# A change to a kernel

A Trainium2 kernel in Tile for eight cores. Each change is traced through the code before it is run; then its result is given, and at the end why.

## The inputs

From the reference program:

~~~python
D_MODEL = 1024
BATCH = 1
SEQ = 1024
DEPTH = 1
ML_H = 4
ML_HD = D_MODEL // 8
ML_W = ML_H * ML_HD
ML_CONV = 4
ML_CHUNK = 64
ATT_H = 8
ATT_KV = 2
ATT_HD = 64
ATT_W = ATT_H * ATT_HD
WINDOW = 128
ATT_BLOCK = WINDOW
ROPE_THETA = 10000.0
MIX_W = ML_W + ATT_W
IN_COLS = 4 * ML_W + 2 * ML_H + ATT_W + 2 * ATT_KV * ATT_HD
D_FF = 2816
FFN_CONV = 3
N_MOD = 6
RMS_EPS = 1e-6
kernel_name = "hybrid_mlstm_swa_convffn_layer"
_drawn_inputs = setup_float32
def setup_float32(seed: int = 0) -> dict:
    key = jax.random.key(0)
    ks = jax.random.split(key, 24)
    f32 = jnp.float32
    nrm = lambda k, shp, s: jax.random.normal(k, shp, f32) * s
    gain = lambda k, shp: 1.0 + 0.05 * jax.random.normal(k, shp, f32)
    L = DEPTH
    f_bias = jnp.linspace(3.0, 6.0, ML_H, dtype=f32)[None, :] + nrm(ks[7], (L, ML_H), 0.1)
    return {
        "x": nrm(ks[0], (BATCH, SEQ, D_MODEL), 1.0),
        "c": nrm(ks[1], (BATCH, D_MODEL), 1.0),
        "w_ada": nrm(ks[2], (L, D_MODEL, N_MOD * D_MODEL), 0.5 * D_MODEL ** -0.5),
        "b_ada": nrm(ks[3], (L, N_MOD * D_MODEL), 0.02),
        "pre_mix_g": gain(ks[4], (L, D_MODEL)),
        "w_in": nrm(ks[5], (L, D_MODEL, IN_COLS), D_MODEL ** -0.5),
        "ml_conv_w": nrm(ks[6], (L, ML_CONV, 2 * ML_W), ML_CONV ** -0.5),
        "ml_conv_b": nrm(ks[8], (L, 2 * ML_W), 0.02),
        "ml_i_b": nrm(ks[9], (L, ML_H), 0.1),
        "ml_f_b": f_bias,
        "ml_norm_g": gain(ks[10], (L, ML_H, ML_HD)),
        "attn_sinks": nrm(ks[11], (L, ATT_H), 1.0),
        "attn_norm_g": gain(ks[12], (L, ATT_W)),
        "w_out": nrm(ks[13], (L, MIX_W, D_MODEL), MIX_W ** -0.5),
        "post_mix_g": gain(ks[14], (L, D_MODEL)),
        "pre_ffn_g": gain(ks[15], (L, D_MODEL)),
        "w_up": nrm(ks[16], (L, D_MODEL, 2 * D_FF), D_MODEL ** -0.5),
        "ffn_conv_w": nrm(ks[17], (L, FFN_CONV, 2 * D_FF), FFN_CONV ** -0.5),
        "ffn_conv_b": nrm(ks[18], (L, 2 * D_FF), 0.02),
        "w_down": nrm(ks[19], (L, D_FF, D_MODEL), D_FF ** -0.5),
        "post_ffn_g": gain(ks[20], (L, D_MODEL)),
    }
def setup_float32(seed=0):
    import zlib
    import numpy as np
    out = dict(_drawn_inputs(seed))
    spreads = {}
    factors = {'pre_mix_g': 3.941,
     'ml_conv_b': 64.0,
     'ml_i_b': 200.0,
     'ml_norm_g': 7.908,
     'attn_sinks': 22.9,
     'attn_norm_g': 4.366,
     'post_mix_g': 4.058,
     'pre_ffn_g': 2.942,
     'ffn_conv_b': 7.449,
     'post_ffn_g': 4.208}
    for name, (base, spread) in spreads.items():
        noise = np.random.default_rng([zlib.crc32(name.encode()), seed]).standard_normal(out[name].shape)
        drawn = base * np.exp(spread * noise) if base else spread * noise
        out[name] = __import__('jax').numpy.asarray(drawn.astype(out[name].dtype))
    for name, factor in factors.items():
        out[name] = (out[name] * factor).astype(out[name].dtype)
    return out
def setup_inputs():
    return {k: jnp.asarray(v).astype(jnp.bfloat16) for k, v in setup_float32(0).items()}
~~~

## The kernel

This version passes the check below. Parts that the changes do not touch are left out, as marked.

~~~python
import math
import numpy as np
import ml_dtypes
import concourse.bass as bass
from concourse import mybir
from concourse.replica_groups import get_dma_mask_from_physical, logical_to_physical_core_id
BF = mybir.dt.bfloat16
F32 = mybir.dt.float32
I32 = mybir.dt.int32
ET = mybir.EngineType
OP = mybir.AluOpType
AF = mybir.ActivationFunctionType
AX = mybir.AxisListType
NEG = -1e30
EPS = 1e-6
LN_S = math.log(0.25 / math.sqrt(128.0))
def input_shard_spec():
    return {
        "w_down": (None, "hbm", None),
        "w_ada": (None, ("core_a", "core_b", "hbm"), None),
        "c": (None, ("core_a", "core_b", "hbm")),
    }
def _consts():
# ... lines 24 to 39 left out
    for b in range(8):
        kt[b, :, 0:128] = eye
        kt[b, :, 148:276] = rope[128 * b:128 * b + 128]
        kt[b, :, 276:404] = rope[128 * b + 128:128 * b + 256]
        am = np.where(ok & (kj >= 128) if b == 0 else ok, 0.0, NEG).astype(ml_dtypes.bfloat16)
        kt[b, :, 404:532] = am.view(np.float32)
        pc = kt[b, :, 128:148]
        pc[:, 0] = 1.0 if b > 0 else 0.0
        pc[:, 1] = 1.0 if b % 2 == 0 else 0.0
        for j in range(8):
            pc[:, 2 + j] = 1.0 if j < b else 0.0
            pc[:, 10 + j] = 0.0 if j < b else NEG
    return kt.reshape(1024, 532), bfc.astype(ml_dtypes.bfloat16)
def _peer(arm, r):
    ph = logical_to_physical_core_id(arm.logical - arm.logical % 8 + r, 0)
    me = int(arm) % 128
    return dict(pid=ph % 8, routing_id=arm.pa.rid, dma_engine_mask=get_dma_mask_from_physical(me, ph))
def _from(arm, r):
    ph = logical_to_physical_core_id(arm.logical - arm.logical % 8 + r, 0)
    return bin(get_dma_mask_from_physical(ph, int(arm) % 128)).count("1")
def kernel(tc, ins, outs):
# ... lines 61 to 65 left out
    V, S, G, T = nc.vector, nc.scalar, nc.gpsimd, nc.tensor
    dep = mybir.DependencyInfo(mybir.DependencyClass.Sync, mybir.DependencyReason.DATA)
    def x2d(n):
        a = ins[n]
        return a.rearrange("o a b -> (o a) b")
    with tc.sbuf_pool(name="sb", bufs=1) as sb, tc.psum_pool(name="ps", bufs=1) as ps:
        def st(shape, dt, name, tag=None):
            return sb.tile(shape, dt, name=name, tag=tag or name)
        def pt(shape=(128, 512), dt=F32, tag="b", bufs=4, name="pb"):
            return ps.tile(list(shape), dt, name=name, tag=tag, bufs=bufs)
        def rsqrt(y, x, bias, scale=1.0):
            t = sb.tile([128, 4], F32, name="lt", tag="lt", bufs=2)[:, 0:x.shape[1]]
            S.activation(t, x, AF.Ln, bias=bias, scale=scale)
            S.activation(y, t, AF.Exp, scale=-0.5)
        mod1 = st([128, 8, 16], F32, "mod1")
        mod2 = st([128, 8, 32], F32, "mod2")
        stall = st([128, 7, 532], BF, "stall")
        halo1 = st([128, 8, 2], BF, "halo1")
        halo2 = st([128, 8, 2], BF, "halo2")
        hxp = st([128, 8, 130], BF, "hxp")
        yr = st([128, 1024], BF, "yr")
        gath = st([128, 4, 7, 256], BF, "gath")
# ... lines 88 to 100 left out
        lnS = st([128, 1], F32, "lnS")
        hxo = st([128, 8, 130], BF, "hxo")
        vaug = st([128, 4, 129], BF, "vaug")
        va = st([128, 2, 2, 65], BF, "va")
# ... lines 105 to 109 left out
        V.memset(zr[:], 0.0)
        V.memset(hxo[:, :, 0:2], 0.0)
        V.memset(vaug[:, :, 128:129], 1.0)
        V.memset(va[:, :, :, 64:65], 1.0)
        for i in range(4):
            V.memset(Sx[i][:], 0.0)
        def ld(t, src, eng=None):
            return (eng or nc.sync).dma_start(out=t, in_=src)
        with tc.manual_schedule(engines={ET.PE, ET.Activation, ET.DVE, ET.Pool, ET.SP}), \
             tc.collective(replica_groups=[list(range(8))],
                           shared_outs=[mod1[:], mod2[:], stall[:], hxp[:], halo1[:], halo2[:], yr[:], gath[:]],
                           sems=11) as cx:
            s_m1, s_m2, s_st, s_h, s_halo, s_y, s_loc, *s_o = cx.sems
            A_ = nc.scalar
# ... lines 124 to 159 left out
            def bulk(t, src):
                d = ld(t, src)
                if len(chain) >= 3:
                    tc.add_manual_dep(d.ins, chain[-3].ins.name, dep, reason="pace")
                chain.append(d)
            wi = {}
            def load_wi(nm, lo, n):
                t = st([128, 8, n], BF, "wi_" + nm)
                wi[nm] = t
                for i in range(n // 256):
                    bulk(t[:, :, i * 256:(i + 1) * 256], win[:, :, lo + i * 256:lo + (i + 1) * 256])
            def load_main():
                load_wi("v", 1024, 512)
                for d in chain:
                    tc.add_manual_dep(d.ins, m1mm.ins.name, dep, reason="pace")
                ld(kt[:, 0:148], d_kt[bass.ds(pid * 128, 128), 0:148])
                load_wi("k", 512, 512)
                ld(kt[:, 148:532], d_kt[bass.ds(pid * 128, 128), 148:532])
                load_wi("kv", 2568, 256)
                load_wi("a", 2056, 512)
                load_wi("q", 0, 512)
            def load_main2():
                load_wi("o", 1536, 512)
                n0 = len(chain)
                for i in range(2):
                    bulk(wa2[:, i * 2048:(i + 1) * 2048], wada[:, 2048 + i * 2048:4096 + i * 2048])
                for m in smc:
                    tc.add_manual_dep(chain[n0].ins, m.ins.name, dep, reason="pace")
                for i in (2, 3, 0, 1):
                    bulk(wo[:, 2 * i:2 * i + 2, :], wov[:, 2 * i:2 * i + 2, :])
# ... lines 190 to 192 left out
            wupv = x2d("w_up").rearrange("(k p) n -> p k n", p=128)
            wu = {}
            def load_wu(j, tag):
                n = 256 if j < 5 else 128
                t = st([128, 8, 2, n], BF, f"wu{j}", tag)
                wu[j] = t
                for gv in range(2):
                    bulk(t[:, :, gv, :], wupv[:, :, bass.ds(cc_ * 1408 + gv * 2816 + j * 256, n)])
            wd = {}
            wdv = x2d("w_down").rearrange("(k p) n -> p k n", p=128)
            def load_wd(j, tag):
                n = 4 if j < 2 else 3
                t = st([128, 4, 1024], BF, f"wd{j}", tag)
                wd[j] = t
                for i in range(0, n, 2):
                    m = min(n, i + 2)
                    bulk(t[:, i:m, :], wdv[:, 4 * j + i:4 * j + m, :])
            pw = pt(tag="y")
            def fill(t, n):
                for _ in range(n):
                    T.matmul(t, warm[:, 0:128], warm[:], start=True, stop=True)
            def warmup(n):
                fill(pw[:], n)
            warmup(5)
            ce = st([128, 1], F32, "ce")
            S.activation(ce[:], cvec[:], AF.Exp, scale=-1.0)
            V.tensor_scalar_add(ce[:], ce[:], 1.0)
            V.reciprocal(ce[:], ce[:])
# ... lines 221 to 224 left out
            for j in range(16):
                mm = T.matmul(pm[:, j:j + 1], wa1[:, j * 128:(j + 1) * 128], cact[:], start=True, stop=True)
                m1mm = mm
            m1p = st([128, 16], F32, "m1p")
# ... lines 229 to 244 left out
            S.activation(junk[:], xh[:], AF.Square, accum_out=ssx[:, 0:1])
            pca = pt(dt=BF, shape=(128, 1024), tag="y")
            T.transpose(pca[:, 0:56], crA[:], ident[0:56, 0:56])
            cA = st([128, 56], F32, "cA")
# ... lines 249 to 253 left out
            def build_dq(tiles, eng):
                for i in tiles:
                    for tap in range(4):
                        c_ = tap * 8 + i
                        if eng is G:
                            G.tensor_tensor(dq[:, c_, :], ident, ccol[:, c_:c_ + 1].to_broadcast([128, 128]), OP.mult)
                        else:
                            V.tensor_scalar_mul(dq[:, c_, :], ident, ccol[:, c_:c_ + 1])
            AB1 = st([128, 16], F32, "AB1")
            V.tensor_reduce(AB1[:], mod1[:].rearrange("p r f -> p f r"), AX.X, OP.add)
            V.tensor_tensor(AB1[:], AB1[:], cA[:, 8:24], OP.add)
            V.scalar_tensor_tensor(AB1[:, 8:16], AB1[:, 8:16], 1.0, cA[:, 0:8], OP.add, OP.mult)
            phs = []
            def x_t(xs_):
                for k4 in range(2):
                    ph = pt(dt=BF, shape=(128, 1024))
                    for kk in range(4):
                        k = 4 * k4 + kk
                        T.transpose(ph[:, kk * 128:(kk + 1) * 128], xs_[:, k * 128:(k + 1) * 128], ident)
                    phs.append(ph)
            x_t(xso)
            pcc = pt(dt=BF, shape=(128, 1024), tag="y")
            T.transpose(pcc[:, 0:48], crow[0:48, :], ident[0:48, 0:48])
            ccol = st([128, 48], F32, "ccol")
            V.tensor_copy(ccol[:], pcc[:, 0:48])
            warmup(2)
            hT = st([128, 8, 256], BF, "hT", "S4")
            def h_evac(own):
                for kk in range(4):
                    for k4 in range(2):
                        k = 4 * k4 + kk
                        dst = hT[:, k, own * 128:own * 128 + 128]
                        src = phs[(0 if own else 2) + k4][:, kk * 128:(kk + 1) * 128]
                        if k4 == 0:
                            V.tensor_scalar(dst, src, AB1[:, 8 + k:9 + k], AB1[:, k:k + 1], OP.mult, OP.add)
                        else:
                            S.activation(dst, src, AF.Identity, bias=AB1[:, k:k + 1], scale=AB1[:, 8 + k:9 + k])
            h_evac(1)
            build_dq((4, 5, 6, 7), G)
# ... lines 293 to 304 left out
            V.scalar_tensor_tensor(fn[:], fr[:], -1.0, fr[:], OP.mult, OP.max)
            S.activation(ge[:], fn[:], AF.Exp, scale=-1.0)
            S.activation(ge[:], ge[:], AF.Ln, bias=1.0)
            V.tensor_scalar_mul(hT[:, :, 125:128], hT[:, :, 125:128], pc[:, 0:1])
            V.scalar_tensor_tensor(fr[:], fr[:], 0.0, ge[:], OP.min, OP.subtract)
            V.tensor_tensor_scan(Fr[:], fr[:], zr[:], 0.0, OP.add, OP.add)
            V.tensor_scalar_add(ir[:], pgs[0][0:4, 0:128], bfc_[:, 0:1])
            V.tensor_tensor(ar[:], ir[:], Fr[:], OP.subtract)
# ... lines 313 to 317 left out
            def qk_proj(base, jps=(0, 1)):
                for jp in jps:
                    pu = pt(shape=(128, 2, 256))
                    for jj in range(2):
                        j = 2 * jp + jj
                        for k in range(8):
                            T.matmul(pu[:, jj, 0:131], wi["q" if base == 0 else "k"][:, k, j * 128:(j + 1) * 128], hT[:, k, 125:256], start=k == 0, stop=k == 7)
                    i = base + 2 * jp
                    (S.copy if jp == (base == 0) else V.tensor_copy)(wie[:, i:i + 2, 0:131], pu[:, :, 0:131])
            def qk_conv(base, mm_only=False):
                pq_ = pt(shape=(128, 4, 128))
                for j in range(4):
                    i = base + j
                    T.matmul(pq_[:, j, :], crow[:], ident[:, 32 + i:33 + i].to_broadcast([128, 128]), start=True, stop=False)
                    for tap in range(4):
                        T.matmul(pq_[:, j, :], dq[:, tap * 8 + i, :], wie[:, i, tap:tap + 128], start=False, stop=tap == 3)
                if mm_only:
                    return pq_
                qk_silu(base, pq_)
            thq = []
            def qk_silu(base, pq_, both=True):
                th = sb.tile([128, 4, 128], F32, name="th", tag="rp1", bufs=1)
                S.activation(th[:], pq_[:], AF.Tanh, scale=0.5)
                if both:
                    V.scalar_tensor_tensor(qkT[:, base:base + 4, :], th[:], 1.0, pq_[:], OP.add, OP.mult)
                else:
                    thq.append(th)
            def gate_cols():
                pT_ = pt(tag="y")
                id4 = identf[0:4, 0:4]
                T.matmul(pT_[:, 12:16], Mr[:, 127:128].to_broadcast([4, 128]), id4, start=True, stop=True)
                T.matmul(pT_[:, 16:20], Fr[:, 127:128].to_broadcast([4, 128]), id4, start=True, stop=True)
                T.transpose(pT_[:, 0:4], ar[:], id4)
                T.transpose(pT_[:, 4:8], Mr[:], id4)
                T.transpose(pT_[:, 8:12], Fr[:], id4)
                return pT_
# ... lines 354 to 358 left out
            S.copy(vaug[:, :, 0:128], pv[:].rearrange("p (h d) -> p h d", h=4))
            pq4 = qk_conv(4, True)
            pT_ = gate_cols()
            T.transpose(pT_[:, 256:512].bitcast(BF)[:, 0:24], crC[:], ident[0:24, 0:24])
            GC = st([128, 20], F32, "GC")
# ... lines 364 to 367 left out
            V.tensor_tensor(wsb[:], acol, AFt[:, 0:4], OP.subtract)
            S.activation(wsb[:], wsb[:], AF.Exp, bias=lnS[:])
            stm = st([128, 532], BF, "stm")
            V.tensor_copy(stm[:, 516:532].bitcast(F32), AFt)
# ... lines 372 to 376 left out
            V.tensor_copy(cC[:], pT_[:, 256:512].bitcast(BF)[:, 0:24])
            pkv = pt(shape=(128, 2, 256))
            def kv_proj(i):
                for k in range(8):
                    T.matmul(pkv[:, i, :], hT[:, k, i * 128:(i + 1) * 128], wi["kv"][:, k, :], start=k == 0, stop=k == 7)
# ... lines 382 to 384 left out
            ktok = st([128, 512], BF, "ktok")
            pk = pt(dt=BF, shape=(128, 1024), tag="y")
            for h in range(4):
                T.transpose(pk[:, h * 128:(h + 1) * 128], qkT[:, 4 + h, :], ident)
            V.tensor_copy(ktok[:], pk[:, 0:512])
            def q_proj():
                pq = pt()
                for k in range(8):
                    T.matmul(pq[:, 0:256], hT[:, k, 128:256], wi["a"][:, k, len(pqs) * 256:(len(pqs) + 1) * 256], start=k == 0, stop=k == 7)
                pqs.append(pq)
            pqs = []
            q_proj()
            smc = []
            for i in range(2):
                pC = pt(shape=(128, 2, 256), tag="y")
                for hh in range(2):
                    h = 2 * i + hh
                    T.matmul(pC[:, hh, 0:129], ktok[:, h * 128:(h + 1) * 128], wv[:, h, :], start=True, stop=True)
                smc.append(S.copy(stm[:, i * 258:(i + 1) * 258].rearrange("p (h d) -> p h d", h=2), pC[:, :, 0:129]))
            load_main2()
            frow = st([88, 128], BF, "frow")
            fcw = x2d("ffn_conv_w")
            def load_frow():
                for tap in range(3):
                    for gv in range(2):
                        i = (tap * 2 + gv) * 11
                        ld(frow[i:i + 11, :], fcw[tap:tap + 1, bass.ds(ccg * 1408 + gv * 2816, 1408)].rearrange("o (k p) -> (o k) p", p=128), G)
                for gv in range(2):
                    i = 66 + gv * 11
                    ld(frow[i:i + 11, :], ins["ffn_conv_b"][:, bass.ds(ccg * 1408 + gv * 2816, 1408)].rearrange("o (k p) -> (o k) p", p=128), G)
            build_dq((0, 1, 2, 3), G)
            ccg = nc.gpsimd.partition_id() & 1
# ... lines 417 to 428 left out
            t1 = sb.tile([128, 2, 2, 64], F32, name="rp1", tag="rp1", bufs=1)
            t2 = sb.tile([128, 2, 2, 64], F32, name="rp2", tag="rp2", bufs=1)
            ksrc = pkv[:, :, 0:128].rearrange("p t (h d) -> p t h d", h=2)
            rb = lambda lo, n: rope[:, :, lo:lo + n].unsqueeze(2).to_broadcast([128, 2, 2, n])
            V.tensor_tensor(t1[:], ksrc, rb(0, 64), OP.mult)
            V.tensor_tensor(t2[:, :, :, 0:32], ksrc[:, :, :, 32:64], rb(64, 32), OP.mult)
            V.tensor_tensor(t2[:, :, :, 32:64], ksrc[:, :, :, 0:32], rb(96, 32), OP.mult)
            V.tensor_tensor(kr[:], t1[:], t2[:], OP.add)
            for g in range(2):
                if g:
                    q_proj()
                pq = pqs[g]
                t1 = sb.tile([128, 4, 64], F32, name="rq1", tag=f"rq1{g}", bufs=1)
                t2 = sb.tile([128, 4, 64], F32, name="rq2", tag=f"rq2{g}", bufs=1)
                qsrc = pq[:, 0:256].rearrange("p (h d) -> p h d", h=4)
                rq = lambda lo, n: rope[:, 1:2, lo:lo + n].to_broadcast([128, 4, n])
                V.tensor_tensor(t1[:], qsrc, rq(0, 64), OP.mult)
                V.tensor_tensor(t2[:, :, 0:32], qsrc[:, :, 32:64], rq(64, 32), OP.mult)
                V.tensor_tensor(t2[:, :, 32:64], qsrc[:, :, 0:32], rq(96, 32), OP.mult)
                V.tensor_tensor(qr[:, :, g, :], t1[:], t2[:], OP.add)
            kaT = st([128, 256], BF, "kaT")
            qaT = st([128, 4, 128], BF, "qaT")
            ptk = pt(dt=BF, shape=(128, 1024), tag="y")
            for i in range(2):
                T.transpose(ptk[:, i * 128:(i + 1) * 128], kr[:, i, :, :].rearrange("p g d -> p (g d)"), ident)
            S.copy(kaT[:], ptk[:, 0:256])
            psc = {}
            def masks():
                for p in range(2):
                    for g in range(2):
                        pb = pt(shape=(128, 2, 256), tag="y")
                        psc[p, g] = pb
                        T.matmul(pb[:], ident, am[:].unsqueeze(1).to_broadcast([128, 2, 256]), start=True, stop=False)
            masks()
            qk_proj(0, (0,))
            ptq = pt(dt=BF, shape=(128, 1024), tag="b")
            for i in range(4):
                T.transpose(ptq[:, i * 128:(i + 1) * 128], qr[:, i, :, :].rearrange("p g d -> p (g d)"), ident)
# ... lines 467 to 472 left out
            for (p, g), pb in psc.items():
                for ii in range(2):
                    T.matmul(pb[:, ii, :], qaT[64 * g:64 * g + 64, 2 * p + ii, :], kaT[64 * g:64 * g + 64, :], start=False, stop=ii == 1)
            for p in range(2):
                c2 = slice(2 * p, 2 * p + 2)
# ... lines 478 to 480 left out
            for p in range(2):
                for g in range(2):
                    for ii in range(2):
                        i = 2 * p + ii
                        S.activation(pr[:, g, i, :], psc[p, g][:, ii, :], AF.Exp, bias=nm[:, g, i:i + 1], scale=0.125)
            pm2 = pt()
            pq_ = qk_conv(0, True)
            pTs = st([128, 4, 2, 2, 128], BF, "pTs", "wi_kv")
            load_wu(0, None)
# ... lines 490 to 496 left out
            for i, sh in enumerate((1, 2, 4)):
                V.tensor_tensor(Sx[i + 1][:, :, 0:8], Sx[i][:, :, 0:8], Sx[i][:, :, sh:sh + 8], OP.add)
            Ax = st([128, 4, 8], F32, "Ax")
            V.tensor_tensor(Ax[:, :, 0:7], sAF[:, :, 0:4].rearrange("p j h -> p h j"), Sx[3][:, :, 0:7], OP.add)
            V.tensor_tensor(Ax[:, :, 0:7], Ax[:, :, 0:7], pc[:, 10:17].unsqueeze(1).to_broadcast([128, 4, 7]), OP.add)
            V.tensor_copy(Ax[:, :, 7:8], Sx[3][:, :, 0:1])
            Mp = st([128, 4], F32, "Mp")
# ... lines 504 to 508 left out
            def carry_i(j, eng):
                q_ = sb.tile([128, 4, 128], BF, name="qs", tag="qs", bufs=7)
                eng.tensor_tensor(q_[:], ident.unsqueeze(1).to_broadcast([128, 4, 128]), Axb[:, :, j:j + 1].to_broadcast([128, 4, 128]), OP.mult)
                qs[j] = q_
            def p_t(i, en):
                pp = pt(dt=BF, shape=(128, 1024), tag="y")
                for g in range(2):
                    for kb in range(2):
                        T.transpose(pp[:, (g * 2 + kb) * 128:(g * 2 + kb + 1) * 128], pr[:, g, i, kb * 128:(kb + 1) * 128], ident)
                (S.copy if en is S else V.tensor_copy)(pTs[:, i, :, :, :].rearrange("p g k t -> p (g k t)"), pp[:, 0:512])
            for j in (0, 1):
                carry_i(j, G)
# ... lines 521 to 527 left out
            V.tensor_tensor(esk[:], nm[:], nsk[:], OP.subtract)
            qk_silu(0, pq_, False)
            po = pt()
            def o_mm(ks):
                for k in ks:
                    T.matmul(po[:], hT[:, k, 128:256], wi["o"][:, k, :], start=k == 0, stop=k == 7)
# ... lines 534 to 536 left out
            for j in range(32):
                T.matmul(pm2[:, j:j + 1], wa2[:, j * 128:(j + 1) * 128], cact[:], start=True, stop=True)
            m2p = st([128, 32], F32, "m2p")
            V.tensor_copy(m2p[:], pm2[:, 0:32])
# ... lines 541 to 543 left out
            cx.wait_inc(s_m2, minc, acquire=[mod2[:]])
            pE = pt(shape=(128, 4, 128))
            T.matmul(pE[0:4, 0, 0:1], Mp[:], identf[:, 0:1], start=True, stop=True)
            Mpr = st([4, 1], F32, "Mpr")
            V.tensor_copy(Mpr[:], pE[0:4, 0, 0:1])
# ... lines 549 to 552 left out
            E2r = st([4, 128], BF, "E2r")
            S.activation(E2r[:], Mtr[:], AF.Exp, bias=Mpr[:, 0:1], scale=-1.0)
            V.scalar_tensor_tensor(qkT[:, 0:4, :], thq[0][:], 1.0, pq_[:], OP.add, OP.mult)
            S.activation(esk[:], esk[:], AF.Exp)
            S.activation(em2[:], em2[:], AF.Exp, scale=2.0)
            o_mm(range(4, 8))
            poa = [pt(shape=(128, 4, 128), tag="y") for _ in range(2)]
            for g in range(2):
                for i in range(4):
                    for kb in range(2):
                        T.matmul(poa[g][:, i, 0:65], pTs[:, i, g, kb, :], va[:, kb, g, :], start=kb == 0, stop=kb == 1)
            DT = st([128, 4, 128], BF, "DT")
            pD = pt(shape=(128, 4, 128))
            sel = [ident[0:4, h:h + 1].to_broadcast([4, 128]) for h in range(4)]
            T.matmul(pD[:], ident, cmask.unsqueeze(1).to_broadcast([128, 4, 128]), start=True, stop=False)
            for h in range(4):
                T.matmul(pD[:, h, :], ah[:], sel[h], start=False, stop=False)
                T.matmul(pD[:, h, :], al[:], sel[h], start=False, stop=False)
            for h in range(4):
                T.matmul(pD[:, h, :], sel[h], nMh[:], start=False, stop=False)
                T.matmul(pD[:, h, :], sel[h], nMl[:], start=False, stop=h == 3)
            for h in range(4):
                T.matmul(pE[:, h, :], sel[h], E2r[:], start=True, stop=True)
            oat = st([128, 2, 4, 64], F32, "oat")
            rd = st([128, 2, 4], F32, "rd")
            for g in range(2):
                V.tensor_tensor(rd[:, g, :], poa[g][:, :, 64], esk[:, g, :], OP.add)
            V.reciprocal(rd[:], rd[:])
            for g in range(2):
# ... lines 582 to 587 left out
            sg = st([128, 4, 128], BF, "sg")
            S.activation(sg[:], po[:].rearrange("p (h d) -> p h d", h=4), AF.Tanh, scale=0.5)
            S.preload_act_table_set("natural_log_exp_and_others")
            S.activation(DT[:], pD[:], AF.Exp, bias=lnS[:])
            ssa = st([128, 1], F32, "ssa")
            S.activation(junk[:, 0:512], oat[:].rearrange("p g i d -> p (g i d)"), AF.Square, accum_out=ssa[:])
# ... lines 594 to 596 left out
            S.mul(hcat[:, 4:8, :].rearrange("p a b -> p (a b)"), oat[:].rearrange("p g i d -> p (g i d)"), ra[:])
            G.tensor_scalar(sg[:], sg[:], 1.0, 0.5, OP.add, OP.mult)
            pS = pt()
            for h in range(4):
                T.matmul(pS[:, h * 128:(h + 1) * 128], qkT[:, 4 + h, :], qkT[:, h, :], start=True, stop=True)
            sD = st([128, 4, 128], BF, "sD")
            cst = st([128, 4, 129], BF, "cst")
            pCs = [pt(shape=(128, 2, 256)) for _ in range(2)]
            fill(pCs[1][:].rearrange("p a b -> p (a b)"), 3)
            for h in range(4):
                for j in range(7):
                    T.matmul(pCs[h // 2][:, h % 2, 0:129], qs[j][:, h, :], stall[:, j, h * 129:(h + 1) * 129], start=j == 0, stop=j == 6)
            V.tensor_tensor(sD[:], pS[:].rearrange("p (h t) -> p h t", h=4), DT[:], OP.mult)
            pN = [pt(shape=(128, 2, 256)) for _ in range(2)]
            for h in range(4):
                T.matmul(pN[h // 2][:, h % 2, 0:129], sD[:, h, :], vaug[:, h, :], start=h % 2 == 0, stop=False)
            for i in range(2):
                (S.copy if i else V.tensor_copy)(cst[:, 2 * i:2 * i + 2, :], pCs[i][:, :, 0:129])
            hcT = st([128, 8, 128], BF, "hcT", "S2c")
            yb = [slice(0, 512), slice(512, 768), slice(768, 1024)]
            py = [pt(tag="y", shape=(128, b.stop - b.start)) for b in yb]
            qs_ = [slice(256 * q, 256 * q + 256) for q in range(4)]
            pths = []
            for jp in range(2):
                pth = pt(dt=BF, shape=(128, 1024))
                for j in range(2):
                    T.transpose(pth[:, j * 128:(j + 1) * 128], hcat[:, 4 + jp * 2 + j, :], ident)
                    pths.append(pth[:, j * 128:(j + 1) * 128])
            for h in range(4):
                T.matmul(pN[h // 2][:, h % 2, 0:129], qE[:, h, :], cst[:, h, :], start=False, stop=h % 2 == 1)
            AB2 = st([128, 32], F32, "AB2")
            V.tensor_reduce(AB2[:], mod2[:].rearrange("p r f -> p f r"), AX.X, OP.add)
            G.tensor_tensor(AB2[:], AB2[:], cA[:, 24:56], OP.add)
            G.tensor_tensor(AB2[:, 0:8], AB2[:, 0:8], cC[:, 0:8], OP.mult)
            G.tensor_tensor(AB2[:, 24:32], AB2[:, 24:32], cC[:, 16:24], OP.mult)
# ... lines 632 to 640 left out
            def out_half(hf):
                for jp, en in ((0, V), (1, S)):
                    pth = pt(dt=BF, shape=(128, 1024))
                    for j in range(2):
                        k = hf * 4 + jp * 2 + j
                        T.transpose(pth[:, j * 128:(j + 1) * 128], hcat[:, k, :], ident)
                    for j in range(2):
                        k = hf * 4 + jp * 2 + j
                        if jp == 0 or hf:
                            V.tensor_scalar_mul(hcT[:, k, :], pth[:, j * 128:(j + 1) * 128], ccol[:, 40 + k:41 + k])
                        else:
                            S.mul(hcT[:, k, :], pth[:, j * 128:(j + 1) * 128], ccol[:, 40 + k:41 + k])
            def out_mm(hf):
                kq = [(hf * 4 + j, q) for j in range(4) for q in range(3)]
                for k, q in kq if hf else sorted(kq, key=lambda t: t[1]):
                    T.matmul(py[q][:], hcT[:, k, :], wo[:, k, yb[q]], start=k == 4, stop=k == 3)
            for h, hp in enumerate(pths):
                V.tensor_scalar_mul(hcT[:, 4 + h, :], hp, ccol[:, 44 + h:45 + h])
            fill(py[0][:], 2)
            out_mm(1)
            V.scalar_tensor_tensor(d2[:], ssm[:], 1.0 / 128, d2[:], OP.mult, OP.add)
            rsqrt(rm[:], d2[:], 0.0)
            for h in range(4):
# ... lines 664 to 669 left out
            T.transpose(pfr[:, 0:88], frow[:], ident[0:88, 0:88])
            fcol = st([128, 88], F32, "fcol")
            S.copy(fcol[:], pfr[:, 0:88])
            def gain_rows(gi, base, nb, cp):
                p_ = pt()
                for j in range(4):
                    r = base + nb * 4 + j
                    T.matmul(p_[:, j * 128:(j + 1) * 128], ident[0:32, r:r + 1].to_broadcast([32, 128]), m2b[:], start=True, stop=True)
                cp(G12[gi][:, nb * 512:(nb + 1) * 512], p_[:])
            G12 = [st([128, 1024], BF, f"G{i}") for i in range(2)]
# ... lines 680 to 683 left out
            ssy, ss1 = (st([128, 4], F32, n) for n in ("ssy", "ss1"))
            tt = st([128, 1024], BF, "tt", "S4b")
            hs_ = [slice(0, 512), slice(512, 1024)]
            ry, r1 = (st([128, 1], F32, n) for n in ("ry", "r1"))
            x1 = st([128, 1024], BF, "x1", "S2d")
            def sums(q, a, src):
                S.activation(junk[:, yb[q]], src, AF.Square, accum_out=a[:, q:q + 1])
                if q == 0:
                    V.tensor_scalar(a[:, 3:4], a[:, 0:1], 1.0 / 1024, EPS, OP.mult, OP.add)
                if q == 1:
                    V.scalar_tensor_tensor(a[:, 3:4], a[:, 1:2], 1.0 / 1024, a[:, 3:4], OP.mult, OP.add)
            for q in range(3):
                sums(q, ssy, py[q][:])
                V.tensor_tensor(tt[:, yb[q]], py[q][:], G12[0][:, yb[q]], OP.mult)
            rsqrt(ry[:], ssy[:, 2:3], ssy[:, 3:4], 1.0 / 1024)
            for q in range(3):
                V.scalar_tensor_tensor(x1[:, yb[q]], tt[:, yb[q]], ry[:], xo[:, yb[q]], OP.mult, OP.add)
            for q in range(3):
                sums(q, ss1, x1[:, yb[q]])
            rsqrt(r1[:], ss1[:, 2:3], ss1[:, 3:4], 1.0 / 1024)
            dg1 = st([128, 128], BF, "dg1")
            V.tensor_scalar_mul(dg1[:], ident, r1[:])
            hlast = st([128, 8, 2], BF, "hlast")
            pf = pt()
            fill(pf[:], 16)
            def h2_evac(k, src, en):
                if en is S:
                    S.activation(hxo[:, k, 2:130], src, AF.Identity, bias=AB2[:, 8 + k:9 + k], scale=AB2[:, 16 + k:17 + k])
                else:
                    V.tensor_scalar(hxo[:, k, 2:130], src, AB2[:, 16 + k:17 + k], AB2[:, 8 + k:9 + k], OP.mult, OP.add)
            for k4 in range(4):
                ph = pt()
                for kk in range(2):
                    k = k4 * 2 + kk
                    ks = slice(k * 128, (k + 1) * 128)
                    T.matmul(ph[:, kk * 128:(kk + 1) * 128], x1[:, ks], dg1[:], start=True, stop=True)
                for kk in range(2):
                    h2_evac(k4 * 2 + kk, ph[:, kk * 128:(kk + 1) * 128], S if k4 % 2 else V)
            hl = V.tensor_copy(hlast[:], hxo[:, :, 128:130])
            S.preload_act_table_set("gelu_apprx_tanh_and_others")
            def load_late():
                n0 = len(chain)
                load_wu(3, "wa2")
                load_wu(4, "wi_a")
                load_wd(2, "wi_q")
                load_wu(5, "wi_kv")
                for d in chain[n0:n0 + 3]:
                    tc.add_manual_dep(d.ins, hl.ins.name, dep, reason="pace")
            load_late()
            for arm in tc.SwitchCoreId([ET.Pool], n=128):
                me = arm.logical % 8
                cx.remote_dma(hxp[:], hxo[:], remote_sem=s_h, **_peer(arm, me ^ 1))
                if me < 7:
                    cx.remote_dma(halo1[:], hlast[:], remote_sem=s_halo, **_peer(arm, me + 1))
                if me % 2 == 1 and me < 7:
                    cx.remote_dma(halo2[:], hlast[:], remote_sem=s_halo, **_peer(arm, me + 2))
                n = 0
                if me > 0:
                    n += _from(arm, me - 1)
                if me % 2 == 1 and me > 1:
                    n += _from(arm, me - 2)
                cx.wait_inc(s_h, _from(arm, me ^ 1), acquire=[hxp[:]])
                if n:
                    cx.wait_inc(s_halo, n, acquire=[halo1[:], halo2[:]])
            for arm in tc.SwitchCoreId([ET.Pool], n=128):
                me = arm.logical % 8
                nl = sum(_from(arm, r) for r in range(me + 1, 8))
                if nl:
                    cx.wait_inc(s_loc, nl, acquire_for_writing=[stm[:]], block_collective=True)
            aT = st([128, 2, 11, 128], BF, "aT", "wi_o")
            aTo, aTp = aT[:, 0], aT[:, 1]
            yq = [pt(tag="y") for _ in range(4)]
            def up_mm(ct, hx, pu, lo, hi):
                for gv in range(2):
                    for k in range(8):
                        T.matmul(pu[:, gv, lo:hi], wu[ct // 2][:, k, gv, (ct % 2) * 128:(ct % 2) * 128 + 128], hx[:, k, lo:hi], start=k == 0, stop=k == 7)
            def act0(ct, pu):
                res = []
                for gv in range(2):
                    t0 = sb.tile([128, 128], F32, name="f0", tag="f0", bufs=6)
                    i = (4 + gv) * 11 + ct
                    S.activation(t0[:], pu[:, gv, 2:130], AF.Identity, bias=fcol[:, 66 + gv * 11 + ct:67 + gv * 11 + ct], scale=fcol[:, i:i + 1])
                    res.append(t0)
                return res
            def conv(ct, pu, t0s):
                f = lambda tap, gv: fcol[:, (tap * 2 + gv) * 11 + ct:(tap * 2 + gv) * 11 + ct + 1]
                t1s, res = [], []
                for gv in range(2):
                    t1 = sb.tile([128, 128], F32, name="f1", tag="f1", bufs=4)
                    V.scalar_tensor_tensor(t1[:], pu[:, gv, 1:129], f(1, gv), t0s[gv][:], OP.mult, OP.add)
                    t1s.append(t1)
                for gv in range(2):
                    t2 = sb.tile([128, 128], BF, name="f2", tag="f2", bufs=6)
                    V.scalar_tensor_tensor(t2[:], pu[:, gv, 0:128], f(0, gv), t1s[gv][:], OP.mult, OP.add)
                    res.append(t2)
                return res
            def gate(ct, own, res, en=G):
                gg = sb.tile([128, 128], BF, name="gg", tag="gg", bufs=3)
                S.activation(gg[:], res[0][:], AF.Gelu_apprx_tanh)
                en.tensor_tensor((aTo if own else aTp)[:, ct, :], gg[:], res[1][:], OP.mult)
            def down(ct, own, nbs=(0, 1), stop=None):
                a = aTo if own else aTp
                for nb in nbs:
                    T.matmul(yq[(0 if own else 2) + nb][:], a[:, ct, :], wd[ct // 4][:, ct % 4, nb * 512:(nb + 1) * 512],
                             start=ct == 0, stop=ct == 10 and not own if stop is None else stop)
            NE = 2
            early = []
            for ct in range(NE):
                pu = pt(shape=(128, 2, 256))
                up_mm(ct, hxo, pu, 2, 130)
                early.append((ct, pu, act0(ct, pu)))
            for nb in range(2):
                gain_rows(1, 24, nb, S.copy)
            V.tensor_copy(hxo[:, :, 0:2], halo1[:])
            V.scalar_tensor_tensor(hxp[:, :, 0:2], hlast[:], pc[:, 1:2], halo2[:], OP.mult, OP.add)
            wait = None
            for ct, pu, t0s in early:
                up_mm(ct, hxo, pu, 0, 2)
                r_ = conv(ct, pu, t0s)
                if wait:
                    gate(*wait)
                wait = (ct, True, r_)
            order = [(ct, False) for ct in range(NE)]
            for ct in range(NE, 6):
                order += [(ct, False), (ct, True)]
            order += [(ct, False) for ct in range(6, 11)] + [(ct, True) for ct in range(6, 11)]
            pend = [(ct, True) for ct in range(NE)]
            for ct, own in order:
                pu = pt(shape=(128, 2, 256))
                up_mm(ct, hxo if own else hxp, pu, 0, 130)
                t0s = act0(ct, pu)
                r_ = conv(ct, pu, t0s)
                gate(*wait, en=V if own and ct > 9 else G)
                wait = (ct, own, r_)
                if len(pend) > 2:
                    down(*pend.pop(0))
                pend.append((ct, own))
                if (ct, own) == (8, True):
                    yp = st([128, 1024], BF, "yp", "S2c")
                    V.tensor_copy(yp[:, 0:512], yq[2][:])
                    S.copy(yp[:, 512:1024], yq[3][:])
                    for arm in tc.SwitchCoreId([ET.Pool], n=128):
                        me = arm.logical % 8
                        cx.remote_dma(yr[:], yp[:], remote_sem=s_y, **_peer(arm, me ^ 1))
                        cx.wait_inc(s_y, _from(arm, me ^ 1), acquire=[yr[:]])
            gate(*wait, en=V)
            for ct, own in pend[:-1]:
                down(ct, own)
            for nb in range(2):
                T.matmul(yq[nb][:], ident, yr[:, nb * 512:(nb + 1) * 512], start=False, stop=False)
            down(*pend[-1], stop=True)
            ssf = st([128, 2], F32, "ssf")
            tf = st([128, 1024], F32, "tf", "S4b")
            bf_ = st([128, 1], F32, "bf_")
            rf = st([128, 1], F32, "rf")
            for nb in range(2):
                S.activation(junk[:, hs_[nb]], yq[nb][:], AF.Square, accum_out=ssf[:, nb:nb + 1])
                if nb:
                    V.tensor_scalar(rf[:], ssf[:, 1:2], 1.0 / 1024, bf_[:], OP.mult, OP.add)
                    G.tensor_tensor(rf[:], rf[:], mhalf[:], OP.pow)
                else:
                    V.tensor_scalar(bf_[:], ssf[:, 0:1], 1.0 / 1024, EPS, OP.mult, OP.add)
                V.tensor_tensor(tf[:, hs_[nb]], yq[nb][:], G12[1][:, hs_[nb]], OP.mult)
            ob = st([128, 1024], BF, "ob", "S2a")
            of = out.rearrange("o a b -> (o a) b")
            for q in range(4):
                V.scalar_tensor_tensor(ob[:, qs_[q]], tf[:, qs_[q]], rf[:], x1[:, qs_[q]], OP.mult, OP.add)
            for arm in tc.SwitchCoreId([ET.Pool], n=128):
                me = arm.logical % 8
                for q, s_ in enumerate(s_o):
                    if me:
                        cx.remote_dma(gath[:, q, me - 1, :], ob[:, qs_[q]], remote_sem=s_, **_peer(arm, 0))
                    else:
                        cx.wait_inc(s_, sum(_from(arm, r) for r in range(1, 8)), acquire=[gath[:, q, :, :]])
            with tc.If(pid == 0):
                nc.sync.dma_start(out=of[0:128, :], in_=ob[:])
                for q in range(4):
                    nc.sync.dma_start(out=of[128:1024, qs_[q]].rearrange("(r p) n -> p r n", p=128), in_=gath[:, q, :, :])
~~~

## The check

Each version is built for the chip and then run in the instruction-level simulator with its race detector on. The run must end, and the outputs must be finite and agree with the reference within bounds. A version can fail by a data race, a semaphore race, a deadlock, NaN or inf, wrong values, a read of memory that it has not written, or a refusal by the build. The simulator fills memory that was never written with NaN and refuses most reads of bytes that still belong to an earlier tile. Tile gives a tile its slot at its first write; tiles of one tag take their slots in the order in which the code first writes them, while other ready work may be reordered; a deadlock over slots is found when the kernel is built. The race detector takes semaphore waits and drains, with what follows from them, as order. Queue order serves between TensorE's matmuls and transposes, except in the row-tile case below; on another engine it does not order a compute instruction's write after an earlier compute instruction's read, whatever the distance. It also counts as data races, when nothing orders them, two engines on one PSUM bank and 32-partition quadrant, reads included; two matmuls from different row tiles of one tiling mode into one bank and quadrant; and two Pool instructions in which different Q7 cores both read or both write the same 16 partitions, the cores being counted from each operand's start partition. A wait on an engine's compute instruction covers its earlier compute instructions. Most reads of SBUF or PSUM bytes last written under another tensor's name are refused, padding included.

## Change 1, to the kernel above

~~~diff
--- before.py
+++ after.py
@@ -756,26 +756,28 @@
             def up_mm(ct, hx, pu, lo, hi):
                 for gv in range(2):
                     for k in range(8):
-                        T.matmul(pu[:, gv, lo:hi], wu[ct // 2][:, k, gv, (ct % 2) * 128:(ct % 2) * 128 + 128], hx[:, k, lo:hi], start=k == 0, stop=k == 7)
+                        T.matmul(pu[gv][:, gv, lo:hi], wu[ct // 2][:, k, gv, (ct % 2) * 128:(ct % 2) * 128 + 128], hx[:, k, lo:hi], start=k == 0, stop=k == 7)
             def act0(ct, pu):
                 res = []
                 for gv in range(2):
                     t0 = sb.tile([128, 128], F32, name="f0", tag="f0", bufs=6)
                     i = (4 + gv) * 11 + ct
-                    S.activation(t0[:], pu[:, gv, 2:130], AF.Identity, bias=fcol[:, 66 + gv * 11 + ct:67 + gv * 11 + ct], scale=fcol[:, i:i + 1])
+                    S.activation(t0[:], pu[gv][:, gv, 2:130], AF.Identity, bias=fcol[:, 66 + gv * 11 + ct:67 + gv * 11 + ct], scale=fcol[:, i:i + 1])
                     res.append(t0)
                 return res
             def conv(ct, pu, t0s):
                 f = lambda tap, gv: fcol[:, (tap * 2 + gv) * 11 + ct:(tap * 2 + gv) * 11 + ct + 1]
                 t1s, res = [], []
-                for gv in range(2):
+                def tap1(gv):
                     t1 = sb.tile([128, 128], F32, name="f1", tag="f1", bufs=4)
-                    V.scalar_tensor_tensor(t1[:], pu[:, gv, 1:129], f(1, gv), t0s[gv][:], OP.mult, OP.add)
+                    V.scalar_tensor_tensor(t1[:], pu[gv][:, gv, 1:129], f(1, gv), t0s[gv][:], OP.mult, OP.add)
                     t1s.append(t1)
-                for gv in range(2):
+                def tap0(gv):
                     t2 = sb.tile([128, 128], BF, name="f2", tag="f2", bufs=6)
-                    V.scalar_tensor_tensor(t2[:], pu[:, gv, 0:128], f(0, gv), t1s[gv][:], OP.mult, OP.add)
+                    V.scalar_tensor_tensor(t2[:], pu[gv][:, gv, 0:128], f(0, gv), t1s[gv][:], OP.mult, OP.add)
                     res.append(t2)
+                for op, gv in ((tap1, 0), (tap0, 0), (tap1, 1), (tap0, 1)) if pu[0] is not pu[1] else ((tap1, 0), (tap1, 1), (tap0, 0), (tap0, 1)):
+                    op(gv)
                 return res
             def gate(ct, own, res, en=G):
                 gg = sb.tile([128, 128], BF, name="gg", tag="gg", bufs=3)
@@ -790,6 +792,7 @@
             early = []
             for ct in range(NE):
                 pu = pt(shape=(128, 2, 256))
+                pu = [pu, pu]
                 up_mm(ct, hxo, pu, 2, 130)
                 early.append((ct, pu, act0(ct, pu)))
             for nb in range(2):
@@ -803,22 +806,30 @@
                 if wait:
                     gate(*wait)
                 wait = (ct, True, r_)
+            KEEP, sent = 5, False
             order = [(ct, False) for ct in range(NE)]
             for ct in range(NE, 6):
                 order += [(ct, False), (ct, True)]
             order += [(ct, False) for ct in range(6, 11)] + [(ct, True) for ct in range(6, 11)]
-            pend = [(ct, True) for ct in range(NE)]
+            pend, pendp = [(ct, True) for ct in range(NE)], []
             for ct, own in order:
+                last = (ct, own) == order[-1]
                 pu = pt(shape=(128, 2, 256))
-                up_mm(ct, hxo if own else hxp, pu, 0, 130)
-                t0s = act0(ct, pu)
-                r_ = conv(ct, pu, t0s)
-                gate(*wait, en=V if own and ct > 9 else G)
+                pus = [pu, pt(shape=(128, 2, 256)) if last else pu]
+                up_mm(ct, hxo if own else hxp, pus, 0, 130)
+                t0s = act0(ct, pus)
+                r_ = conv(ct, pus, t0s)
+                gate(*wait)
                 wait = (ct, own, r_)
-                if len(pend) > 2:
+                if len(pendp) > 2:
+                    down(*pendp.pop(0))
+                elif len(pend) > (2 if ct < NE + 1 else KEEP):
                     down(*pend.pop(0))
-                pend.append((ct, own))
-                if (ct, own) == (8, True):
+                elif own and ct > 5 and pendp:
+                    down(*pendp.pop(0))
+                (pend if own else pendp).append((ct, own))
+                if own and ct > 5 and not pendp and not sent:
+                    sent = True
                     yp = st([128, 1024], BF, "yp", "S2c")
                     V.tensor_copy(yp[:, 0:512], yq[2][:])
                     S.copy(yp[:, 512:1024], yq[3][:])
~~~

### Trace

1. The hunks, in order.
 - `up_mm` and `act0` index `pu[gv][:, gv, ...]`: `pu` becomes a list of one or two PSUM tiles of tag "b".
 - `conv` is split into `tap1` and `tap0`, interleaved when the two entries differ. Tags f1 (4 buffers) and f2 (6 buffers).
 - The early loop adds `pu = [pu, pu]`.
 - The main loop adds `KEEP, sent = 5, False` and a separate list `pendp` for the partner's column tiles. `last` gives the final trip a second "b" tile, and `gate(*wait)` always runs on Pool.
 - The pops go by a three-way `if/elif`. The send of `yp` is now conditioned on `own and ct > 5 and not pendp and not sent`. This touches yq[0..3], `aT`, `yp` (tag S2c), `yr` and s_y.

2. `up_mm`, `act0`, early loop. With `[pu, pu]`, `pu[gv][:, gv, lo:hi]` is the old address, and each gv runs k = 0..7 with start at 0 and stop at 7. On the last trip gv 0 lies in columns 0:256 of one bank and gv 1 in columns 256:512 of another. Written columns 0:130 cover the reads 2:130, 1:129 and 0:128. Each is a [128, 130] fp32 output well under 2 KiB. Closed by the matching index in writer and reader.

3. Banks. Tag "b" has 4 buffers of one bank and tag "y" has 4, which is all 8 banks. The four `yq` tiles hold "y" to the end. Could the final trip's two "b" tiles deadlock? Each "b" tile's readers are that trip's `act0` and `conv`, none of which needs a later tile, so slots free up in order.

4. `conv`. For distinct tiles the order is tap1(0), tap0(0), tap1(1), tap0(1). tap0(0) reads `t1s[0]`, already appended; tap0(1) reads `t1s[1]`. `res` is gv 0 then gv 1 in both orders, as `gate` expects. The f1 pool needs two live tiles out of 4, and f2 holds the previous pair plus the current one, 4 of 6. Closed by those counts.

5. `gate` on Pool for (9, own). Previously V took it on the last trip. Its operands `gg`, `res[1]` and `aT` are SBUF, so the Trainium skill's rule that GpSimd cannot touch PSUM is kept. The final `gate(*wait, en=V)` is unchanged.

6. Order list. With NE = 2 it is 0F, 1F, 2F, 2T, 3F, 3T, 4F, 4T, 5F, 5T, 6F..10F, 6T..10T: 20 trips (T = own). Initially `pend = [0T, 1T]` and `pendp = []`.
 - 0F, 1F, 2F: `pendp` has 0, 1, 2 entries, not above 2; `pend` has 2, not above 2; not own. No pops. `pendp = [0, 1, 2]`.
 - 2T: 3 > 2, down(0F). `pendp = [1, 2]`, `pend = [0, 1, 2]`.
 - 3F: 2 > 2 is false, 3 > 5 is false. `pendp = [1, 2, 3]`.
 - 3T: down(1F); `pend` has 4.
 - 4F: none. 4T: down(2F); `pend` has 5.
 - 5F: 5 > 5 is false. 5T: down(3F); `pendp = [4, 5]`, `pend = [0..5]`, 6 entries.

7. Middle trips.
 - 6F: `pendp` has 2; `pend` 6 > 5, so down(0T) with start=True on yq[0] and yq[1]. `pend = [1..5]`, `pendp = [4, 5, 6]`.
 - 7F: down(4F). 8F: down(5F). 9F: down(6F). 10F: down(7F). `pendp = [8, 9, 10]`.
 Start flags hold: 0F opened yq[2] and yq[3], 0T opened yq[0] and yq[1], each in its own bank. Each popped tile's `gate` precedes its `down` in code.

8. Does `pendp` empty in the own tail, so that the send is emitted?
 - 6T: 3 > 2, down(8F). `pendp = [9, 10]`; `pend = [1..6]`, 6 entries. `not pendp` is false.
 - 7T: 2 > 2 is false; `len(pend)` 6 > 5 is true, so down(1T). The third branch, `elif own and ct > 5 and pendp`, is skipped. Append 7T: 6 entries again.
 - 8T: down(2T), 6 entries. 9T: down(3T), 6 entries. 10T: down(4T), `pend = [5..10]`.
 Each own trip pops one and appends one, so `pend` enters every one of 7T..10T at 6, and the third branch is never reached. `pendp` stays `[9F, 10F]` and `sent` stays False.

9. What hangs on that. The guarded block holds the only printed `cx.remote_dma(yr[:], yp[:], remote_sem=s_y, ...)` and the only printed `cx.wait_inc(s_y, ..., acquire=[yr[:]])`. Python evaluates the guard at build time, so no core gets either instruction. The block is absent on all eight cores alike, so nobody waits on s_y and this causes no hang. The partner's tiles 9 and 10 also never enter yq[2] or yq[3].

10. The reads that remain. After the loop `pend[:-1]` gives down(5T)..down(9T). Then `T.matmul(yq[nb][:], ident, yr[:, nb * 512:(nb + 1) * 512], start=False, stop=False)` still runs for both halves. `yr` is a [128, 1024] BF tile with its own tag. No other printed line writes it; some of the setup lines are left out, and nothing printed relies on a fill there. Its bytes are therefore never written, and the simulator holds NaN in them.

11. Could the damage stay hidden? `ident` times NaN sums into every column of yq[0] and yq[1], which feed `ssf`, `rf`, `tf` and `ob`. So the never-written read, if not stopped at once, turns into NaN in the output. Even with a hidden zero fill of `yr`, the partner's whole half of the down product would be missing, giving wrong values.

12. Remaining places. `yp` is never created, so S2c is simply not taken over from `hcT`. The tail `down(*pend[-1], stop=True)` is 10T, closing yq[0] and yq[1]. Neither adds a fault.

13. Weighing. The finding is certain on every schedule, since list lengths alone decide it. First met is the PE read of `yr` with no writer; NaN in the output is its consequence, and wrong values would need an unseen fill. A refusal by the builder over an unacquired shared buffer is possible, but no printed line shows it. The forecast is a read of never-written memory.

Verdict before the run: it reads memory that it has not written, or goes out of bounds (chance of passing: 3 in 100).

### Result

The version read memory that it had not written, or went out of bounds.

~~~text
concourse.bass_interp.WorkerFailure: Worker process crashed during simulation: 1 (exit code 1), 2 (exit code 1), 3 (exit code 1), 4 (exit code 1), 5 (exit code 1), 6 (exit code 1), 7 (exit code 1), 8 (exit code 1)
Worker 1 raised RuntimeError: Attempt to read data for sbuf tensor yr_106 (id: 12) accessed memory that's uninitialized
(The other workers' errors are in this exception's `raised`, and on stderr.)
~~~

## Trying a fix

Step 8 found it. Trips 7T to 10T each enter with six entries in `pend`, so the `KEEP` branch always beats `elif own and ct > 5 and pendp`, and the send that fills `yr` is never emitted. The message's uninitialized `yr_106` (id 12) is that buffer, as step 10 said. The repair tried here is to drain `pendp` first in the own tail.

~~~diff
--- before.py
+++ after.py
@@ -822,10 +822,8 @@
                 gate(*wait)
                 wait = (ct, own, r_)
-                if len(pendp) > 2:
+                if len(pendp) > 2 or (own and ct > 5 and pendp):
                     down(*pendp.pop(0))
                 elif len(pend) > (2 if ct < NE + 1 else KEEP):
                     down(*pend.pop(0))
-                elif own and ct > 5 and pendp:
-                    down(*pendp.pop(0))
                 (pend if own else pendp).append((ct, own))
                 if own and ct > 5 and not pendp and not sent:
~~~

Now 6T, 7T and 8T pop 8F, 9F and 10F, so `pendp` empties at 8T and `yp` is sent once, with all eleven partner tiles summed. 9T and 10T pop 1T and 2T; the tail takes 3T to 9T, then `yr`, then 10T with stop. Each `gate` precedes its `down`, and 0T still opens `yq[0]` and `yq[1]`. The remaining risk is a fault elsewhere in the two-bank last trip or on Pool, which looks small. Chance of passing: 93 in 100.

The patched version passed the check.

The patched version passed in the simulator (it was not run on a chip), which confirms that draining `pendp` first in the own tail cures the fault. The send stays at trip (8, True), `KEEP` still holds own downs back, and only the branch that the new condition makes redundant goes. The second bank of the last trip and `gate` on Pool passed with it, but no run tested either alone.

## Why change 1 failed

A branch of an `if/elif` chain that stands behind a condition which each trip restores is never reached: one pop and one append leave `pend` above `KEEP`. Before the change one list took a pop at every own-tail trip, so tile 10 of the partner went just ahead of the unconditional send at (8, True).

The code decides that a chip is harmed too (not run there): no partner contribution arrives, stale `yr` bytes are added, and partner tiles 9 and 10 are never multiplied.

The trace in hindsight. The forecast was right, by the real cause. Step 8 decided it, and recounting steps 6 and 7 gives the same lists.

Step 10 left open whether an omitted line fills `yr`; the message settles that the bytes read were not written. It also settles the doubt in step 13 about a builder refusal, since the simulation started. The missing partner tiles 9 and 10, named in step 9, are a second effect of the same rule; the patched version multiplies both before its send. The NaN of step 11 was not reached.

To carry over. When a send is moved behind a condition on a work list, run the list lengths through every trip and confirm that the condition comes true before the receiver's buffer is read; an earlier `if` or `elif` can starve the branch that drains the list.
